# A change to a kernel

A Trainium2 kernel in raw Bass. Each change is traced through the code before it is run; then its result is given, and at the end why.

## The inputs

From the reference program:

~~~python
D_MODEL = 1024
BATCH = 1
SEQ = 512
DEPTH = 1
N_MEM = 256
XATTN_HEADS = 4
XATTN_HEAD_DIM = D_MODEL // XATTN_HEADS
D_FF = 2816
GLA_HEADS = 4
GLA_DK = 64
GLA_DV = 128
GLA_KEY_W = GLA_HEADS * GLA_DK
GLA_VAL_W = GLA_HEADS * GLA_DV
GATE_RANK = 16
GATE_TAU = 16.0
CHUNK = 64
CONV_W = 512
CONV_K = 3
D_MIX = GLA_VAL_W + CONV_W
EPS = 1e-6
IN_SPLITS = (GLA_KEY_W, GLA_KEY_W, GLA_VAL_W, GLA_VAL_W, GATE_RANK, GATE_RANK,
             CONV_W, CONV_W, CONV_W)
D_IN = sum(IN_SPLITS)
DEPTH_2 = 2
N_MIXERS = 2
N_META = 16
N_HEADS = 16
QK_NOPE_DIM = 64
QK_ROPE_DIM = 32
QK_HEAD_DIM = QK_NOPE_DIM + QK_ROPE_DIM
V_HEAD_DIM = 64
Q_LORA_RANK = 384
KV_LORA_RANK = 256
ROPE_THETA = 10000.0
Q_BLOCK = 128
POOL_WINDOWS = (2, 4, 8, 16)
N_POOL_GROUPS = len(POOL_WINDOWS)
POOL_GROUP_DIM = D_MODEL // N_POOL_GROUPS
CONV_WIDTH = 3
NORM_EPS = 1e-6
N_MLA_LAYERS = len(range(0, DEPTH_2, N_MIXERS))
N_POOL_LAYERS = DEPTH_2 - N_MLA_LAYERS
_drawn_inputs = setup_inputs
def setup_inputs(seed=0):
    out = dict(first_inputs(seed))
    for name, value in second_inputs(seed + 1).items():
        if name != "x":
            out[name + "_2"] = value
    return out
def setup_inputs(seed=0):
    import zlib
    import numpy as np
    out = dict(_drawn_inputs(seed))
    spreads = {}
    factors = {'ffn1_norm': 3.031,
     'gla_norm': 5.481,
     'conv_b': 3.444,
     'xattn_norm': 8.0,
     'mem_norm': 7.861,
     'ffn2_norm': 5.431,
     'ffn_conv_b_2': 5.291}
    for name, (base, spread) in spreads.items():
        noise = np.random.default_rng([zlib.crc32(name.encode()), seed]).standard_normal(out[name].shape)
        drawn = base * np.exp(spread * noise) if base else spread * noise
        out[name] = __import__('jax').numpy.asarray(drawn.astype(out[name].dtype))
    for name, factor in factors.items():
        out[name] = (out[name] * factor).astype(out[name].dtype)
    return out
~~~

## The kernel

This version passes the check below. Parts that the changes do not touch are left out, as marked.

~~~python
from contextlib import ExitStack
import numpy as np
import concourse.bass as bass
from concourse import mybir
F32 = mybir.dt.float32
F32R = mybir.dt.float32r
U32 = mybir.dt.uint32
ALU = mybir.AluOpType
ACT = mybir.ActivationFunctionType
AX = mybir.AxisListType
P = 128
D = 1024
# ... lines 13 to 32 left out
MH, NOPE, ROPE, VD = 16, 64, 32, 64
# ... lines 34 to 93 left out
    def wait(self, eng, key):
        eng.wait_ge(self.sem, self.order[key])
# ... lines 96 to 99 left out
class Seven:
    def __init__(self, n, nt, f0, inv, index, last, x_form):
        self.n, self.nt, self.f0, self.inv, self.index = n, nt, f0, inv, index
# ... lines 103 to 119 left out
def program(nc, ctx, A, out):
# ... lines 121 to 147 left out
    def column(name, index, tile, n=1):
        for g, group in enumerate(GROUP_ROWS):
            at = 0
            for nm, ix, rows in group:
                if nm == name and ix == index:
# ... lines 153 to 294 left out
    PS = [ctx.enter_context(nc.psum_tensor(f"PS{i}", [P, 2, 512], F32)) for i in range(4)]
# ... lines 296 to 342 left out
    pe_m = Signal(sem("pe_m"))
    job_summed = Signal(sem("job_summed"))
    job_read = Signal(sem("job_read"))
    act_m = Signal(sem("act_m"))
    dve_m = Signal(sem("dve_m"))
# ... lines 348 to 425 left out
    for p in range(MH // 2):
# ... lines 427 to 456 left out
    O_OUT = PHASE["mla"] + 6 + 3 * MH // 4
# ... lines 458 to 475 left out
        at = PHASE[name] + 2 * SEVEN_PARTS[0][1] + KD
# ... lines 477 to 490 left out
    def slot_free(act, n):
# ... lines 492 to 511 left out
        elif O_OUT + 5 <= n < O_OUT + KD:
            pe_m.wait(act, ("s", MH - 1, 1))
        elif PHASE["cffn0"] <= n < PHASE["cffn0"] + 4:
            pe_m.wait(act, ("pv", len(SEQ) // 2 - 1))
# ... lines 516 to 656 left out
    def psv(pair, blk):
        return PS[pair][:, 0, :] if blk == 1 else PS[pair][:, :, 0:width(blk) // 2]
# ... lines 659 to 666 left out
        at = LAST_AT if blk == 3 else 0
# ... lines 668 to 702 left out
    def outs_of(pair, blk):
        return [(PS[pair][:, c, 0:w], c0, w) for c, c0, w in chunks(blk)]
    def pe_norm(pe, s, pair, blk):
        pe.wait_ge(acc_done, KD * s + KD)
        for ps, c, w in outs_of(pair, blk):
            ins = nc.tensor.matmul(ps, ones, acc[:, c:c + w], start=True, stop=True)
        return ins
    def pe_square(pe, s, pair, blk, k):
        pe.wait_ge(sq_done, KD * s + k + 1)
        for ps, c, w in outs_of(pair, blk):
# ... lines 713 to 785 left out
    def dve_norm(dve, link, s, pair, blk, rc=0):
# ... lines 787 to 791 left out
        if rc:
            link(nc.vector.tensor_scalar(ms[:, w:w + rc], PS[pair][:, 1, 0:rc], 1.0 / D, EPS, ALU.mult, ALU.add))
        total = PS[3][:, 1, :] if s == S_FFN1 else psv(pair, blk)
# ... lines 795 to 798 left out
    def gain_of(name, index):
        return lambda m: column(name, index, m)
# ... lines 801 to 807 left out
    def row_loads():
        loads = []
        for g, group in enumerate(GROUP_ROWS):
            at = 0
            for name, index, n in group:
                v = A[name]
                for ix in ((index,) if isinstance(index, int) else index or ()):
# ... lines 815 to 938 left out
    def pe_last_rows(pe, n, pi, f0, nt):
        def turn_x(t, pair):
            for k in range(KD):
                ins = nc.tensor.transpose(PS[pair][:, k // 4, (k % 4) * P:(k % 4 + 1) * P],
# ... lines 943 to 1469 left out
    def act_out(act):
# ... lines 1471 to 1478 left out
        def x_rows(t, pair):
            turned.wait(act, ("x_out", t))
            act_end.inc(nc.scalar.activation(by_half(out_tok[:, t, :]), PS[pair][:, :, :], ACT.Copy), ("x_out", t))
# ... lines 1482 to 1562 left out
    def pe_mixer(pe):
# ... lines 1564 to 1638 left out
        def output(h, beside=None):
# ... lines 1640 to 1643 left out
            for t in range(4):
# ... lines 1645 to 1654 left out
                if t < 3 and beside:
                    tiles(beside[0], [beside[1] + t])
# ... lines 1657 to 1682 left out
        for at in range(KD):
# ... lines 1684 to 1763 left out
    def act_mixer(act):
# ... lines 1765 to 1839 left out
        act_out_units(act, n + W_OUT, S_XAT, beside=lambda m: act_memory(act, m))
    def act_out_units(act, n, s, d=None, gain=None, beside=None):
        for m in range(KD):
# ... lines 1843 to 1847 left out
            if beside:
                beside(m)
    def dve_out_units(dve, n, s, d=None, gain=None, beside=None):
        for m in range(KD):
# ... lines 1852 to 1856 left out
            if beside:
                beside(m)
    def dve_mixer(dve, link):
# ... lines 1860 to 1973 left out
        def lower(h):
            src = o_gla[:, h % 2, :] if h < 4 else cv[:, h - 4, :]
            dve.wait_ge(x_hi, KD * D_MIXO + MIXO_ORDER.index(h) + 1)
# ... lines 1977 to 1980 left out
        def normed(h):
            act_mix.wait(dve, ("osd", h))
            newton(link, OSD[h], OMS[h], rt[:, 0:S1], OSD[h])
            if h >= 2:
                dve.wait_ge(x_lo, KD * D_MIXO + MIXO_ORDER.index(h - 2) + 1)
# ... lines 1986 to 2019 left out
        dve_out_units(dve, n + W_OUT, S_XAT, beside=lambda m: dve_memory(dve, link, m))
# ... lines 2021 to 2036 left out
    def pe_xat(pe):
# ... lines 2038 to 2084 left out
        def beside(x):
# ... lines 2086 to 2092 left out
        def query(j):
            def ready(k):
                if j == 0:
                    pe.wait_ge(x_lo, KD * D_XAT + k + 1)
                if j >= 2 and k == KD // 2:
                    beside(2 * (j - 2))
# ... lines 2099 to 2104 left out
            if j >= 2:
                beside(2 * (j - 2) + 1)
# ... lines 2107 to 2250 left out
        if static(m) and m == 0:
            dve.wait_ge(meta_hi, 1)
            nc.vector.tensor_tensor(XLO[:, :, 0:META], meta_t[:, :, :], XHI[:, :, 0:META].bitcast(F32),
                                    ALU.subtract).then_inc(meta_lo, 1)
        dve.wait_ge(x_hi, m + (KD * D_MLA + 1))
        nc.vector.scalar_tensor_tensor(XLO[:, m, META:S2], xt(m, 1), fin_gain(m), XHI[:, m, META:S2].bitcast(F32), ALU.mult,
                                       ALU.subtract).then_inc(x_lo, 1)
        dve_acc(dve, S_FIN, m, j, S1)
    def act_fin(act):
        for k in range(KD):
            if k == KD // 2:
                hi_to(act, PHASE["mla"] + 2)
            act.wait_ge(acc_done, KD * S_MLA + k - 1)
            nc.scalar.activation(sq[:, k % 2, 0:S1], xt(k, 1), ACT.Square, scale=G_FIN(k)).then_inc(sq_done, 1)
        hi_to(act, PHASE["mla"] + 3)
        act.wait_ge(norm_ms, S_MLA + 1)
        act_rsqrt(act, sd[:, 0:S2], ms[:, 0:S2]).then_inc(norm_sd, 2)
    def dve_fin(dve, link):
        dve.wait_ge(norm_sum, len([x for x in range(S_FIN + 1) if x not in PE_SUMMED]))
        fin_sum = PS[(PHASE["mla"] + 2) % 4][:, 0, :]
        nc.vector.tensor_scalar(fin_ms, fin_sum, 1.0 / D, EPS, ALU.mult, ALU.add).then_inc(norm_ms, 1)
        link(nc.vector.memset(ms[:, 0:META], EPS))
        nc.vector.tensor_copy(acc[:, 0:META], meta_sq[:, :])
        dve.wait_ge(norm_ms, S_FIN + 1)
        link(nc.vector.tensor_scalar(ms[:, META:S2], fin_ms, EPS, None, ALU.mult))
        for k in range(KD):
            dve.wait_ge(sq_done, KD * S_MLA + k + 1)
            to = acc[:, META:S2]
            if k == 0:
                nc.vector.tensor_copy(to, sq[:, 0, 0:S1]).then_inc(acc_done, 1)
            else:
                dve.wait_ge(acc_done, KD * S_MLA + k)
                nc.vector.tensor_tensor(to, to, sq[:, k % 2, 0:S1], ALU.add).then_inc(acc_done, 1)
        dve.wait_ge(norm_sum, len([x for x in range(S_MLA + 1) if x not in PE_SUMMED]))
        nc.vector.scalar_tensor_tensor(two(ms[:, 0:S2]), psv((PHASE["mla"] + 3) % 4, 2), 1.0 / D, two(ms[:, 0:S2]), ALU.mult,
                                       ALU.add).then_inc(norm_ms, 1)
        dve.wait_ge(norm_sd, S_MLA + 1)
        newton(link, rn[:, 0:S2], ms[:, 0:S2], rt[:, 0:S2], sd[:, 0:S2])
    FIN_X_AT = {14: 0, 24: 1, 34: 2, 44: 3, 54: 4, 64: 5, 70: 6, 74: 7}
    def dve_fin_x(dve, link, x):
        if x == 5:
            dve.wait_ge(fin_sd, 1)
            newton(link, fin_rn[:, :], fin_ms, rt[:, 0:S1], fin_rn[:, :])
        if x in FIN_X_AT:
            k = FIN_X_AT[x]
            link(nc.vector.scalar_tensor_tensor(xt(k, 1), xt(k, 1), G_FIN(k), fin_rn[:, :], ALU.mult, ALU.mult))
    ITEMS = (4, 2, 1, 3, 0)
    KEYS = {j: META + P * j for j in range(5)}
    QROW = {j: max(META + P * (j - 1), 0) for j in range(5)}
    OFF = {}
    for j in ITEMS:
        OFF[j] = sum((i + 1) * P for i in ITEMS[:ITEMS.index(j)])
    WIDE = PS[0][:, :, :].rearrange("p b c -> p (b c)")
    TURN = PS[2][:, :, :].rearrange("p b c -> p (b c)")
    PLACE = {4: WIDE[:, 0:528], 2: WIDE[:, 528:800], 1: WIDE[:, 800:944], 3: PS[1][:, 0, 0:400], 0: PS[1][:, 0, 400:416]}
    GROUPS = ((4, 2, 1), (3, 0))
    NI = len(ITEMS)
    PAIRS = MH // 2
    SEQ = [(2 * p + a, j) for p in range(PAIRS) for j in ITEMS for a in range(2)]
    def group_of(j):
        return 0 if j in GROUPS[0] else 1
    class Job:
        def __init__(self, unit, kind, at, last):
            self.unit, self.kind, self.at, self.last = unit, kind, at, last
    def kv_jobs(t):
        at = [("k", (a, c)) for a in range(2) for c in range(2)] + [("v", (0, 1)), ("v", (2, 3)), ("v", (4,))]
        return [Job(3 * t + 1, kind, (t,) + x if kind == "k" else (t, x), i == len(at) - 1) for i, (kind, x) in enumerate(at)]
    def q_jobs(p):
        return [Job(3 * (p // 2) + 2 * (p % 2), "q", (p, a, c), a == 1 and c == 1) for a in range(2) for c in range(2)]
    FIRST_JOBS = q_jobs(0) + kv_jobs(0)
    JOB_SLOTS = (0, 1, 2, 3, 4, 5, 6, 7, 8, 9, 10, 11, 14, 16, 18)
    PRE_JOBS = q_jobs(1)
    JOB_AT = {x: [] for x in range(len(SEQ))}
    for t in range(MH // 4):
        beside = q_jobs(2 * t + 1) + (q_jobs(2 * t + 2) + kv_jobs(t + 1) if t + 1 < MH // 4 else [])
        for i, job in zip(JOB_SLOTS, beside):
            if t or i >= len(PRE_JOBS):
                JOB_AT[4 * NI * t + i].append(job)
    JOBS = FIRST_JOBS + PRE_JOBS + [job for x in range(len(SEQ)) for job in JOB_AT[x]]
    job_summed.declare(*[(j.kind, j.at) for j in JOBS if not j.last])
# ... lines 2331 to 2340 stand in the diff
    def job_ahead(job):
        at = JOBS.index(job)
        same = [i for i in range(at) if bank_at(i) == bank_at(at)]
        return JOBS[same[-1]] if same else None
    def job_wait(eng, job, n, signal, unit_signal):
        if job.last:
            eng.wait_ge(unit_signal, n + job.unit + 1)
        else:
            signal.wait(eng, (job.kind, job.at))
    SCORES_AT = {4: (2, 0), 6: (2, 1), 7: (3, 0), 9: (3, 1)}
    def scores_at(x):
        if x % (2 * NI) not in SCORES_AT:
            return None
        d, g = SCORES_AT[x % (2 * NI)]
        h = 2 * (x // (2 * NI)) + d
        return (h, g) if h < MH else None
    def pe_mla_order():
        o = [("s", h, g) for h in range(2) for g in range(2)]
        for x in range(len(SEQ)):
            o.append(("t", x))
            if scores_at(x):
                o.append(("s",) + scores_at(x))
            if x % 2 == 0 and x:
                o.append(("pv", x // 2 - 1))
        return o + [("pv", len(SEQ) // 2 - 1)]
    PROBS_AT = {0: ((1, 1),), 1: ((1, 3),), 2: ((1, 0),), 5: ((2, 4),), 6: ((2, 2), (2, 1)), 7: ((2, 3),),
                8: ((2, 0), (3, 4)), 9: ((3, 2),)}
    PROBS_FIRST = ((0, 4), (0, 2), (0, 1), (0, 3), (0, 0), (1, 4), (1, 2))
    def probs_at(x):
        return [(2 * (x // (2 * NI)) + d, j) for d, j in PROBS_AT.get(x % (2 * NI), ()) if 2 * (x // (2 * NI)) + d < MH]
    def evac_at(x):
        p, i = x // (2 * NI), x % (2 * NI)
        if i == 5:
            return (p, 1)
        if i == 2 and p:
            return (p - 1, 0)
        return None
    def act_mla_order():
        o = [("p",) + at for at in PROBS_FIRST]
        for x in range(len(SEQ)):
            o.append(("tc", x))
            o += [("p",) + at for at in probs_at(x)]
            if evac_at(x):
                o.append(("oh",) + evac_at(x))
        return o + [("oh", PAIRS - 1, 0)]
    MAXIMA_AT = {0: (1, 1), 5: (2, 0), 7: (2, 1), 8: (3, 0)}
    def maxima_at(x):
        if x % (2 * NI) not in MAXIMA_AT:
            return None
        d, g = MAXIMA_AT[x % (2 * NI)]
        h = 2 * (x // (2 * NI)) + d
        return (h, g) if h < MH else None
    SCALED_AT = {6: ((2, 4), (2, 2)), 7: ((2, 1),), 8: ((2, 3),), 9: ((2, 0), (3, 4)), 0: ((1, 2),), 1: ((1, 1),),
                 2: ((1, 3),), 3: ((1, 0),)}
    SCALED_FIRST = ((0, 4), (0, 2), (0, 1), (0, 3), (0, 0))
    def scaled_at(x):
        return [(2 * (x // (2 * NI)) + d, j) for d, j in SCALED_AT.get(x % (2 * NI), ()) if 2 * (x // (2 * NI)) + d < MH]
    def dve_mla_order():
        o = [("max", 0, j) for j in GROUPS[0] + GROUPS[1]] + [("pn",) + at for at in SCALED_FIRST]
        o += [("max", 1, j) for j in GROUPS[0]] + [("pn", 1, 4)]
        for x in range(len(SEQ)):
            if maxima_at(x):
                h, g = maxima_at(x)
                o += [("max", h, j) for j in GROUPS[g]]
            o += [("pn",) + at for at in scaled_at(x)]
            if evac_at(x):
                o.append(("ol",) + evac_at(x))
        return o + [("ol", PAIRS - 1, 0)]
    pe_m.declare("qsum", "sums", "dup", *pe_mla_order())
    act_m.declare(*[(a, t) for t in range(5) for a in ("chi", "csq")], "qsd", "kvsd", "krope", *act_mla_order())
    dve_m.declare(*[(a, t) for t in range(4) for a in ("clo", "cacc")], ("clo", 4), "qms", ("cacc", 4), "kr", "kvms", "ct",
                  "rkv",
                  *dve_mla_order())
    def latent(t):
        if t < 3:
            return cq_hi[:, t, 0:S2], cq_lo[:, t, 0:S2], column("mla_q_norm_2", 0, t), acc, t
        return ckv_hi[:, t - 3, 0:S2], ckv_lo[:, t - 3, 0:S2], column("mla_kv_norm_2", 0, t - 3), r_kv, t - 3
    def two(ap):
        return ap.rearrange("p (c w) -> p c w", c=2)
    flat_cq = cq[:, :, :].rearrange("p t w -> p (t w)")
    kv_ms, kv_sd = flat_cq[:, 0:S2 + 5], flat_cq[:, S2 + 6:2 * S2 + 11]
    def pe_mla(pe):
        n = PHASE["mla"]
        for j in range(6):
# ... lines 2425 to 2430 left out
            def ready(k, j=j):
# ... lines 2432 to 2435 left out
                if j == 5 and k == 2:
                    pe.wait_ge(unit_read, n + 4)
                    dve_m.wait(pe, ("cacc", 2))
# ... lines 2439 to 2446 left out
        dve_m.wait(pe, ("cacc", 4))
# ... lines 2448 to 2450 left out
        dve_m.wait(pe, "qms")
# ... lines 2452 to 2456 left out
        for job in FIRST_JOBS[:2]:
            pe_job(pe, n, job)
        dve_m.wait(pe, "kr")
# ... lines 2460 to 2462 left out
        dve_m.wait(pe, "kvms")
        for i, job in enumerate(FIRST_JOBS[2:], 2):
# ... lines 2465 to 2469 left out
        for job in PRE_JOBS[:3]:
# ... lines 2471 to 2474 left out
        job_wait(pe, PRE_JOBS[3], n, job_read, unit_read)
        for x in range(len(SEQ)):
            pe_turn(pe, x)
            if scores_at(x):
                pe_scores(pe, n, *scores_at(x))
            for job in JOB_AT[x]:
                pe_job(pe, n, job)
            if x % 2 == 0 and x:
                pe_values(pe, n, x // 2 - 1)
            if x in EARLY_OUT:
                pe_mla_out(pe, n + 3 * MH // 4, *EARLY_OUT[x])
        pe_values(pe, n, len(SEQ) // 2 - 1)
        n += 3 * MH // 4
        act_m.wait(pe, ("p", MH - 1, GROUPS[1][-1]))
        pe_out_half(pe, n, 1, 0, ks=range(KD - 1))
        dve_m.wait(pe, ("ol", PAIRS - 1, 0))
        pe_mla_out(pe, n, 0, range(KD - 1, KD))
        pe_h.inc(pe_out_half(pe, n, 1, 0, ks=range(KD - 1, KD)), ("oa", 1))
        for j in range(2, KD):
            if j == 3:
                pe.wait_ge(unit_read, n + 1)
            if j > 3:
                act_h.wait(pe, ("ma", j - 3))
            pe_h.inc(pe_out_half(pe, n, j, 0), ("oa", j))
        def sum_a(k):
            if k == 4:
                dve_h.wait(pe, ("aa", KD - 1))
                pe_h.inc(nc.tensor.matmul(PS[SUM_PAIR][:, 0, 0:CW], ones, acc[:, 0:CW], start=True, stop=True), "sa")
        for j in range(1, KD):
            if j > 3:
                pe.wait_ge(unit_read, n + j - 2)
            pe_out_half(pe, n, j, 1, sum_a if j == 1 else None).then_inc(unit_summed, 1)
    def pe_out_half(pe, n, j, c, ready=None, ks=None):
        return pe_unit(pe, n + j, 0, FLAT[n + j], lambda k: hi(k, 2), lambda k: lo(k, 2), outs_of(out_pair(j), 2)[c:c + 1],
                       ready, signal=False, wait=False, ks=ks)
    SUM_PAIR = 2
    def pe_skewed(pe, n):
        def half(j, c, ready):
            return pe_unit(pe, n + j, 0, FLAT[n + j], lambda k: hi(k, 2), lambda k: lo(k, 2),
                           outs_of((n + j) % 4, 2)[c:c + 1], ready, signal=c == 1, wait=False)
        def sums():
            pe.wait_ge(acc_done, KD * (S_MLAP + 1))
            nc.tensor.matmul(PS[SUM_PAIR][:, 1, 0:CW], ones, acc[:, CW:S2], start=True, stop=True).then_inc(norm_sum, 1)
            dve_h.wait(pe, ("ah", KD - 1))
            pe_h.inc(nc.tensor.matmul(PS[SUM_PAIR][:, 0, 0:CW], ones, acc[:, 0:CW], start=True, stop=True), "sha")
        def first_a(k):
            if k == 3:
                sums()
            dve_h.wait(pe, ("la", k))
        act_h.wait(pe, ("ma", KD - 1))
        half(0, 0, first_a)
        half(1, 0, None)
        half(2, 0, None)
        dve_h.wait(pe, "msha")
        half(3, 0, None)
        pe.wait_ge(unit_read, n)
        half(0, 1, lambda k: pe.wait_ge(x_lo, KD * D_CF0 + k + 1))
        half(1, 1, None)
        def sum_b(k):
            if k == 4:
                pe.wait_ge(acc_done, KD * (S_CF0 + 1))
                nc.tensor.matmul(PS[SUM_PAIR][:, 1, 0:CW], ones, acc[:, CW:S2], start=True, stop=True).then_inc(norm_sum, 1)
        half(2, 1, sum_b)
        pe.wait_ge(norm_ms, S_CF0 + 1)
        half(3, 1, None)
    EARLY_OUT = {x: (j, ks) for x, j, ks in (
        (len(SEQ) - 9, 0, range(0, 1)), (len(SEQ) - 8, 0, range(1, 2)), (len(SEQ) - 7, 0, range(2, 3)),
        (len(SEQ) - 6, 0, range(3, 4)), (len(SEQ) - 5, 0, range(4, 5)), (len(SEQ) - 4, 0, range(5, 6)),
        (len(SEQ) - 3, 0, range(6, 7)))}
    def out_pair(j):
        return (0, 1, 3)[j % 3]
    def pe_mla_out(pe, n, j, ks):
        if ks[0] == 0 and j == 0:
            act_m.wait(pe, ("p", MH - 1, GROUPS[0][-1]))
            dve_m.wait(pe, ("ol", PAIRS - 3, 0))
        if j == 0 and ks[0] == KD - 2:
            dve_m.wait(pe, ("ol", PAIRS - 2, 0))
        pe_unit(pe, n + j, 0, FLAT[n + j], lambda k: hi(k, 2), lambda k: lo(k, 2), outs_of(out_pair(j), 2),
                signal=ks[-1] == KD - 1, wait=ks[0] == 0, ks=ks)
    def pe_job(pe, n, job):
# ... lines 2555 to 2560 stand in the diff
        if job.kind == "v":
            for i, j in enumerate(job.at[1]):
                for k in range(2):
                    c0 = (2 + k) * 2 * P
                    wh, wl = w_hi[:, s, c0:c0 + 2 * P], w_lo[:, s, c0:c0 + 2 * P]
                    for w, x, st, sp_ in ((wh, ckv_hi, k == 0, False), (wl, ckv_hi, False, False), (wh, ckv_lo, False, k == 1)):
                        ins = nc.tensor.matmul(bank[:, i * 256:(i + 1) * 256], x[:, k, j * P:(j + 1) * P], w, start=st, stop=sp_)
        else:
            _, a, c = job.at
            x_hi_, x_lo_, kt = (cq_hi, cq_lo, 3) if job.kind == "q" else (ckv_hi, ckv_lo, 2)
            for k in range(kt):
                c0 = (2 * k + a) * P
                wh, wl = w_hi[:, s, c0:c0 + P], w_lo[:, s, c0:c0 + P]
                for w, x, st, sp_ in ((wh, x_hi_, k == 0, False), (wh, x_lo_, False, False), (wl, x_hi_, False, k == kt - 1)):
                    ins = nc.tensor.matmul(bank[:, 0:CW], w, x[:, k, c * CW:(c + 1) * CW], start=st, stop=sp_)
        if job.last:
            ins.then_inc(unit_summed, 1)
        else:
            job_summed.inc(ins, (job.kind, job.at))
    def pe_scores(pe, n, h, g):
        if g == 0:
            pe.wait_ge(unit_read, n + q_jobs(h // 2)[0].unit + 1)
            job_read.wait(pe, ("k", (h // 4, 1, 1)))
        if h:
            for j in GROUPS[g]:
                act_m.wait(pe, ("p", h - 1, j))
        def product(j, c0, c1, start, stop):
            q, k = q4[:, h % 4, QROW[j]:QROW[j] + P], k8[:, h % 8, c0:c1]
            return nc.tensor.matmul(PLACE[j][:, c0:c1], q, k, start=start, stop=stop)
        if g == 0:
            product(4, 0, 512, True, True)
            product(4, 512, 528, True, False)
            product(2, 0, KEYS[2], False, False)
            ins = product(1, 0, KEYS[1], False, True)
        else:
            product(3, 0, KEYS[3], True, False)
            ins = product(0, 0, KEYS[0], False, True)
        pe_m.inc(ins, ("s", h, g))
    def turn_at(x):
        h, j = SEQ[x]
        at = 512 * (h % 2) if j < 4 else 0
        return TURN[:, at:at + (j + 1) * P]
    def pe_turn(pe, x):
        h, j = SEQ[x]
        dve_m.wait(pe, ("pn", h, j))
        if x and (j == 4 or (j == 2 and h % 2 == 0)):
            act_m.wait(pe, ("tc", x - 1))
        elif x >= 2:
            act_m.wait(pe, ("tc", x - 2))
        for i in range(j + 1):
            k0 = OFF[j] + i * P
            ins = nc.tensor.transpose(turn_at(x)[:, i * P:(i + 1) * P], pr[:, h % 2, k0:k0 + P], ident)
        pe_m.inc(ins, ("t", x))
    def pe_values(pe, n, y):
# ... lines 2615 to 2620 stand in the diff
            pe.wait_ge(unit_read, n + kv_jobs(p // 2)[0].unit + 1)
        act_m.wait(pe, ("tc", 2 * y + 1))
        nq = META if j == 0 else P
        for i in range(j + 1):
            for a in range(2):
                h, p0 = 2 * p + a, VD * a
                dst = PS[3][p0:p0 + VD, 1, 0:P] if j == 4 else PS[3][p0:p0 + VD, 0, QROW[j]:QROW[j] + nq]
                ins = nc.tensor.matmul(dst, v4[:, h // 4 % 2, i, h % 4 * VD:(h % 4 + 1) * VD], pt[:, (2 * y + a) % 4, i, 0:nq],
                                       start=(i == 0), stop=(i == j))
        pe_m.inc(ins, ("pv", y))
    def prob(h, j):
        return pr[:, h % 2, OFF[j]:OFF[j] + KEYS[j]]
    def evacuated(part):
        return (slice(0, 400), PS[3][:, 0, 0:400]) if part == 0 else (slice(400, S2), PS[3][:, 1, 0:P])
    HI_AT = {5: 4, 9: 5, 19: 6}
    HELD_AT = {73: 2, 74: 3, 76: 4, 77: 5, 79: 6}
    A_HALF, B_HALF = slice(0, CW), slice(CW, S2)
    SQ_B = [sq[:, 0, A_HALF], sq[:, 1, A_HALF], sq[:, 0, B_HALF], sq[:, 1, B_HALF], g_act[:, A_HALF], g_act[:, B_HALF],
            hid[:, A_HALF], hid[:, B_HALF]]
    pe_h.declare(*[("oa", j) for j in range(1, KD)], "sa", "sha")
    act_h.declare(("qa", 0), *[(a, j) for j in range(1, KD) for a in ("qa", "ma")], "sda",
                  *[(a, k) for k in range(KD) for a in ("ha", "qh")], "sdha")
    dve_h.declare(*[("aa", j) for j in range(KD)], "msa",
                  *[(a, k - d) for k in range(KD + 2) for a, d in (("ps", 0), ("la", 1), ("pa", 0), ("ah", 2)) if 0 <= k - d < KD],
                  "msha")
    def act_mla(act):
        n = PHASE["mla"]
        hi_to(act, n + 4)
        for t in range(5):
            if t in (1, 3):
                hi_to(act, n + 5 + t // 2)
            act.wait_ge(unit_read, n + t + 1)
            h, _, g, _, _ = latent(t)
            act_m.inc(nc.scalar.activation(h, cq[:, t % 3, :], ACT.Identity, scale=g), ("chi", t))
            if t >= 2:
                dve_m.wait(act, ("cacc", t - 2))
            act_m.inc(nc.scalar.activation(sq[:, t % 2, 0:S2], cq[:, t % 3, :], ACT.Square), ("csq", t))
        dve_m.wait(act, "qms")
        act_m.inc(act_rsqrt(act, sd[:, 0:S2], ms[:, 0:S2]), "qsd")
        hi_to(act, n + 7)
        dve_m.wait(act, "kvms")
        act_m.inc(act_rsqrt(act, kv_sd, kv_ms), "kvsd")
        n += 6
        pe_m.wait(act, "dup")
        for i in range(8):
            ins = nc.scalar.activation(two(k8[NOPE:, i, :]), PS[3][NOPE:, :, 0:CW], ACT.Copy)
        act_m.inc(ins, "krope")
        act_rsqrt(act, fin_rn[:, :], fin_ms).then_inc(fin_sd, 1)
        hi_to(act, n + 3)
        def probs(h, j):
            dve_m.wait(act, ("max", h, GROUPS[group_of(j)][-1]))
            if h >= 2:
                pe_m.wait(act, ("t", SEQ.index((h - 2, j))))
            act_m.inc(nc.scalar.activation(prob(h, j), PLACE[j], ACT.Exp, bias=mst[:, h, j, 0:1], accum_out=mst[:, h, j, 1:2]),
                      ("p", h, j))
        def turned_copy(x):
            h, j = SEQ[x]
            pe_m.wait(act, ("t", x))
            if x >= 4:
                pe_m.wait(act, ("pv", x // 2 - 2))
            nq = P if j else META
            act_m.inc(nc.scalar.activation(pt[:, x % 4, 0:j + 1, 0:nq], turn_at(x).rearrange("p (i q) -> p i q", q=P)[:, :, 0:nq],
                                           ACT.Copy), ("tc", x))
        def upper(p, part):
            at, src = evacuated(part)
            pe_m.wait(act, ("pv", NI * p if part else NI * p + NI - 1))
            act_m.inc(nc.scalar.activation(XHI[:, p, at], src, ACT.Copy), ("oh", p, part))
        act.wait_ge(mla_zero, 1)
        for at in PROBS_FIRST:
            probs(*at)
        for x in range(len(SEQ)):
            t, i = x // (4 * NI), x % (4 * NI)
            if i in HI_AT:
                hi_to(act, n + min(3 * t + HI_AT[i], 3 * MH // 4 + 1))
            if x in HELD_AT:
                hi_to(act, O_OUT + HELD_AT[x])
            turned_copy(x)
            for at in probs_at(x):
                probs(*at)
            if evac_at(x):
# ... lines 2701 to 2757 left out
    def dve_mla(dve, link):
        n = PHASE["mla"]
        R = rn[:, 0:S2]
        for t in range(5):
# ... lines 2762 to 2767 left out
            dve_m.inc(nc.vector.scalar_tensor_tensor(l, cq[:, t % 3, :], g, h.bitcast(F32), ALU.mult, ALU.subtract), ("clo", t))
            if t == 4:
                pe_m.wait(dve, "qsum")
                dve_m.inc(nc.vector.tensor_scalar(two(ms[:, 0:S2]), psv(0, 2), 1.0 / QL, EPS, ALU.mult, ALU.add), "qms")
            act_m.wait(dve, ("csq", t))
            if at == 0:
                dve_m.inc(nc.vector.tensor_copy(a[:, 0:S2], sq[:, t % 2, 0:S2]), ("cacc", t))
            else:
                dve_m.wait(dve, ("cacc", t - 1))
                dve_m.inc(nc.vector.tensor_tensor(a[:, 0:S2], a[:, 0:S2], sq[:, t % 2, 0:S2], ALU.add), ("cacc", t))
# ... lines 2778 to 2781 left out
        dve_m.inc(nc.vector.tensor_tensor(q4[:, 1, :], q4[:, 0, :], rope, ALU.mult), "kr")
        pe_m.wait(dve, "sums")
        link(nc.vector.tensor_scalar(two(kv_ms[:, 0:S2]), psv(1, 2), 1.0 / KVL, EPS, ALU.mult, ALU.add))
        dve_m.inc(nc.vector.tensor_scalar(kv_ms[:, S2:S2 + 5], PS[0][:, 0, 0:5], 1.0 / KVL, EPS, ALU.mult, ALU.add), "kvms")
        act_m.wait(dve, "qsd")
        newton(link, ct[:, :], ms[:, 0:S2], rt[:, 0:S2], sd[:, 0:S2])
        dve_m.inc(nc.vector.scalar_tensor_tensor(ct[:, :], rope, MLA_SCALE, ct[:, :], ALU.mult, ALU.mult), "ct")
        act_m.wait(dve, "kvsd")
        w = S2 + 5
        newton(link, r_kv[:, 0:w], kv_ms, rt[:, 0:w], kv_sd, lambda ins: dve_m.inc(ins, "rkv"))
        dve_m.wait(dve, "rkv")
        n += 6
        for job in FIRST_JOBS:
# ... lines 2795 to 2798 left out
        def maximum(h, j, masked):
            dve.wait_ge(scores_masked, masked)
            dve_m.inc(nc.vector.tensor_reduce(mst[:, h, j, 0:1], PLACE[j], AX.X, ALU.max, negate=True), ("max", h, j))
# ... lines 2802 to 2814 left out
        def scaled(h, j):
            act_m.wait(dve, ("p", h, j))
            link(nc.vector.reciprocal(mst[:, h, j, 2:3], mst[:, h, j, 1:2]))
            dve_m.inc(nc.vector.tensor_scalar(prob(h, j), prob(h, j), mst[:, h, j, 2:3], None, ALU.mult), ("pn", h, j))
        def lower(p, part):
            at, src = evacuated(part)
            act_m.wait(dve, ("oh", p, part))
            dve_m.inc(nc.vector.tensor_tensor(XLO[:, p, at], src, XHI[:, p, at].bitcast(F32), ALU.subtract), ("ol", p, part))
# ... lines 2823 to 2835 left out
        for x in range(len(SEQ)):
            if maxima_at(x):
                maxima(*maxima_at(x))
            for job in JOB_AT[x - 1] if x else ():
# ... lines 2840 to 2920 left out
    def dve_job(dve, n, job):
        job_wait(dve, job, n, job_summed, unit_summed)
        bank, r = job_bank(job), []
        if job.kind == "q":
# ... lines 2925 to 2927 left out
        elif job.kind == "k":
# ... lines 2929 to 2941 left out
        else:
            job_read.inc(r[-1], (job.kind, job.at))
# ... lines 2944 to 2959 left out
    PRODUCT_BANKS = [(3, 0), (2, 0), (3, 1), (2, 1), (0, 1), (0, 0)]
    def product_bank(i):
        pair, c = PRODUCT_BANKS[i % 6]
        return PS[pair][:, c, 0:QW[i // KD]]
# ... lines 2964 to 2997 left out
    def keep_busy(times, pair=0):
        for _ in range(times):
            nc.tensor.matmul(PS[pair][:, 1, 0:P], ident, ident, start=True, stop=True)
# ... lines 3001 to 3074 left out
        (first_out, _, wa), (second_out, at, wb) = outs_of(3, 3)
# ... lines 3076 to 3505 left out
def kernel(**inputs):
# ... lines 3507 to 3510 left out
    for name in INPUTS + ("const",):
        a = constant_tile() if name == "const" else np.ascontiguousarray(inputs[name])
        arrays["in_" + name] = a
        views[name] = nc.dram_tensor("in_" + name, a.shape, mybir.dt.from_np(a.dtype), kind="ExternalInput").ap()
    out = nc.dram_tensor("out_0", (1, S1, D), F32, kind="ExternalOutput").ap()
# ... lines 3516 to 3518 left out
~~~

## The check

Each version is built for the chip and then run in the instruction-level simulator with its race detector on. The run must end, and the outputs must be finite and agree with the reference within bounds. A version can fail by a data race, a semaphore race, a deadlock, NaN or inf, wrong values, a read of memory that it has not written, or a refusal by the build. The simulator fills memory that was never written with NaN and refuses most reads of bytes that still belong to an earlier tile.

## Change 1, to the kernel above

~~~diff
--- before.py
+++ after.py
@@ -2331,10 +2331,13 @@
     job_read.declare(*[(j.kind, j.at) for j in JOBS if not j.last])
     JOB_BANKS = [(2, 0), (2, 1), (0, 0), (0, 1), (1, 0), (1, 1), (2, 0), (2, 1), (3, 0), (3, 1), (1, 1),
                  (3, 0), (3, 1), (2, 0), (2, 1)]
-    LATE_BANK = (1, 1)
+    LATE_BANK, VALUE_BANK = (1, 1), (3, 1)
     KEY_BANK = 8
     def bank_at(at):
-        return JOB_BANKS[at] if at < len(JOB_BANKS) else LATE_BANK
+        if at < len(JOB_BANKS):
+            return JOB_BANKS[at]
+        job = JOBS[at]
+        return VALUE_BANK if job.kind == "k" and job.at[2] == 0 else LATE_BANK
     def job_bank(job):
         pair, c = bank_at(JOBS.index(job))
         return PS[pair][:, c, :]
@@ -2555,6 +2558,8 @@
         ahead = job_ahead(job)
         if ahead:
             job_wait(pe, ahead, n, job_read, unit_read)
+        if job.kind == "k" and job.at[0] and job.at[2] == 0:
+            dve_m.wait(pe, ("ol", 2 * job.at[0] - 2, 1))
         m = n + job.unit
         pe.wait_ge(lo_done, 2 * (m + 1))
         s, bank = m % SPLIT, job_bank(job)
@@ -2615,6 +2620,8 @@
         p, j = y // NI, ITEMS[y % NI]
         if p and j == 4:
             dve_m.wait(pe, ("ol", p - 1, 1))
+            if p % 2 and p // 2 + 1 < MH // 4:
+                job_read.wait(pe, ("k", (p // 2 + 1, 1, 0)))
         if p and j == 2:
             dve_m.wait(pe, ("ol", p - 1, 0))
         if j == 4 and p % 2 == 0:
~~~

### Trace

1. Hunks in order.
   - Hunk 1 adds `VALUE_BANK = (3, 1)`. `bank_at` now sends jobs with index 15 or more, kind "k" and c = 0, to PS[3] bank 1; the other late jobs stay on (1, 1).
   - Hunk 2 adds a PE wait in `pe_job` on `("ol", 2t-2, 1)` for k jobs with t ≥ 1 and c = 0.
   - Hunk 3 adds a PE wait in `pe_values` on job_read `("k", (p//2+1, 1, 0))` for odd p, at j = 4.

2. Indices. FIRST_JOBS has 4 + 7 = 11 entries and PRE_JOBS 4, so the 15 JOB_BANKS entries cover exactly those. At t = 0, slots 4–7 hold q_jobs(2), slots 8–11 hold k (1,0,0), (1,0,1), (1,1,0), (1,1,1), and 14, 16, 18 hold v. The moved jobs therefore run at x = 8, 10; 28, 30; 48, 50. `job.at[2]` exists for every k tuple, and v stops at the kind test.

3. Are the new keys declared? `evac_at` gives part 1 for every p at x = 10p+5, so ("ol", 0/2/4, 1) exist. No k job is last (the last is v `(4,)`), so (k, (1..3, 1, 0)) are in job_read. For p = 7, `p // 2 + 1` is 4, and the guard skips it. Every key resolves.

4. Who else uses (3, 1) in the loop? `pe_values` with j == 4 writes `PS[3][p0:p0 + VD, 1, 0:P]` at x = 10p+2: 2, 12, 22, 32, 42, 52, 62, 72. Other items use bank 0. `evacuated(1)` reads bank 1 on ACT, then DVE.

5. Could a k job overwrite values not yet evacuated? At x = 8, pv 0 (x = 2) is the latest user. `upper` reads after ("pv", 0); `lower` waits `("oh", p, part)` before its read and then signals ("ol", 0, 1). The new wait covers the DVE read directly and the ACT read through that chain. For t = 2, pv 10 at x = 22 pairs with ol(2,1); for t = 3, pv 20 at x = 42 pairs with ol(4,1). All three match.

6. Could the next values product overwrite a k result before DVE reads it? At x = 12, p = 1 waits ol(0,1) and job_read (1,1,0). p = 3 at x = 32 takes (2,1,0), and p = 5 at x = 52 takes (3,1,0). The earlier k (t,0,0) is settled by `job_ahead`: k (t,1,0) waits for its read before writing. Even p ≥ 2 follows p−1's values, guarded by the existing ol(p−1,1).

7. First use of (3, 1) by a late job: `job_ahead` finds index 12, a PRE job, whose read is awaited; `job_wait(pe, PRE_JOBS[3], ...)` before the loop also precedes pv 0. On (1, 1), k (1,0,1) now finds q (2,1,1), a last job, and waits unit_read n+3+1, as `job_wait` writes it. v (0,1) finds k (1,1,1).

8. Does the first-matmul clear hurt an open group? The Trainium skill's PSUM page says such a matmul clears bits across the whole 2 KiB bank on its quadrants. The pv group in (3, 1) opens and closes inside one `pe_values` call, and k writes start and stop inside one `pe_job`. Products in (3, 0) are another bank. Width `0:CW` is 264 columns, below 512.

9. Can the waits deadlock? At x = 8, ol(0,1) sits at DVE x = 5, needing oh(0,1) at ACT x = 5 and pv 0 at PE x = 2; the maxima there need scores from PE x = 4. Nothing needs PE x = 8.
   - At x = 10, the read of (1,0,0) is at DVE x = 9. Earlier DVE work needs scores (3,0), issued at PE x = 7.
   - At x = 12, the read of (1,1,0) is at DVE x = 11 via `JOB_AT[x - 1]`. Before it, maxima (3,1) needs scores from PE x = 9, and pn(3,2) needs an exponential at ACT x = 9, whose tc 9 needs pv 2, issued at PE x = 6. No dependency reaches PE x = 12. Periods 28–32 and 48–52 repeat this.

10. Losing the (1, 1) wait lets k (1,0,0) start before q (2,1,1) is read. Its inputs are still gated by `lo_done`, and PE and DVE keep the JOBS order, so the signal counts still identify one producer each. The bodies of the k evacuation are left out, but `job_bank` supplies their bank.

11. Bank conflicts: DVE reading (3, 1) beside PE or ACT in (3, 0) uses different banks, which the same page calls clean. `pe_mla_out` reaches pair 3 only after the loop.

12. Forecast: no fault is found. The riskiest access is the k product into (3, 1) between two pv groups; `dve_m.wait(pe, ("ol", 2 * job.at[0] - 2, 1))` closes its front and the job_read wait in `pe_values` its back. The version is expected to pass.

Verdict before the run: it passes the check (chance of passing: 90 in 100).

### Result

The version passed the check. It also gave the right result on a Trainium2 chip.

## Why change 1 passed

A near version failed with a data race:

~~~text
PsumBankConflict: PSUM bank conflict (core 0): Activation READ(PS3) and the earlier PE WRITE(PS3) both use PSUM bank 7, partitions 0-31, and nothing orders them: the earlier instruction is PE instruction #6636 and engine Activation is only synchronized with PE instructions through #6627.
Prior Instruction I-14650 :  PE Matmult out=[dt.float32@PS3_set+640:[[1024, 128], [1, 264]]] in=[dt.float32r@cq_hi_set+1416:[[1728, 128], [1, 264]], dt.float32r@w_lo_set+512:[[2048, 128], [1, 128]]] start_tensor_calc=False stop_tensor_calc=True tile_size=(128, 128) tile_position=(0, 0)  update:S[job_summed]++1
[cut]
~~~

From that version to this one:

~~~diff
--- before.py
+++ after.py
@@ -2332,14 +2332,14 @@
     JOB_BANKS = [(2, 0), (2, 1), (0, 0), (0, 1), (1, 0), (1, 1), (2, 0), (2, 1), (3, 0), (3, 1), (1, 1),
                  (3, 0), (3, 1), (2, 0), (2, 1)]
-    LATE_BANK, SECOND_BANK = (1, 1), (3, 2)
+    LATE_BANK, VALUE_BANK = (1, 1), (3, 1)
     KEY_BANK = 8
     def bank_at(at):
         if at < len(JOB_BANKS):
             return JOB_BANKS[at]
-        beside = [job for x in range(len(SEQ)) for job in JOB_AT[x] if job.kind != "v"]
-        return SECOND_BANK if JOBS[at].kind != "v" and beside.index(JOBS[at]) % 2 else LATE_BANK
+        job = JOBS[at]
+        return VALUE_BANK if job.kind == "k" and job.at[2] == 0 else LATE_BANK
     def job_bank(job):
         pair, c = bank_at(JOBS.index(job))
-        return PS[3][:, 1, P:] if (pair, c) == SECOND_BANK else PS[pair][:, c, :]
+        return PS[pair][:, c, :]
     def job_ahead(job):
         at = JOBS.index(job)
@@ -2559,4 +2559,6 @@
         if ahead:
             job_wait(pe, ahead, n, job_read, unit_read)
+        if job.kind == "k" and job.at[0] and job.at[2] == 0:
+            dve_m.wait(pe, ("ol", 2 * job.at[0] - 2, 1))
         m = n + job.unit
         pe.wait_ge(lo_done, 2 * (m + 1))
@@ -2619,4 +2621,6 @@
         if p and j == 4:
             dve_m.wait(pe, ("ol", p - 1, 1))
+            if p % 2 and p // 2 + 1 < MH // 4:
+                job_read.wait(pe, ("k", (p // 2 + 1, 1, 0)))
         if p and j == 2:
             dve_m.wait(pe, ("ol", p - 1, 0))
~~~

The weak point is PS[3] bank 1, shared by `pe_values` at j == 4, its readers `upper` and `lower`, and now the c = 0 key jobs. Before such a key job writes, `dve_m.wait(pe, ("ol", 2 * job.at[0] - 2, 1))` holds PE until DVE has read the values; `lower` itself waits for `("oh", p, part)`, so the ACT read is finished too. Before the next values product, PE waits for job_read of `("k", (p // 2 + 1, 1, 0))`, and `job_ahead` covers the key job before it.

The near version lacked both waits. Its `PS[3][:, 1, P:]` put odd-indexed q and k jobs beside the values, in other columns of the same bank. The message's PE write, at PS3+640 (512 + 128), is a q job by its `cq_hi` input. The Activation read is not printed; likely it is `upper` reading `PS[3][:, 1, 0:P]`.

The rule, from the Trainium skill's PSUM page and matching the message: two engines may not be in one bank and quadrant together, even at disjoint columns. This version keeps late q jobs out of that bank and orders the k jobs on both sides. Either new wait removed alone: not run.

The trace in hindsight. Steps 5 and 6 decided it: the new wait covers both readers, and the job_read wait covers the next product.

Step 11 is false in "`pe_mla_out` reaches pair 3 only after the loop": its printed calls all have j = 0, so `out_pair(0)` gives pair 0. Pair 3 is reached after the loop by `pe_out_half` at j = 2. The conclusion about the loop stands.

The other counts hold: x = 8, 10, 28, 30, 48, 50 for the moved jobs, and 12, 32, 52 for the guarded products.

Step 10 rested on left-out `dve_job` bodies, and step 9 did not trace the later periods line by line; the pass settles both for the simulator, and the chip run gave the right result.

To carry over. When jobs move into a PSUM bank that another engine evacuates, check the order by bank and not by columns: the new write must wait for the last read of the old data, and the next old-style write for the read of the new.
